# A change to a kernel

A Trainium2 kernel in Tile. Each change is traced through the code before it is run; then its result is given, and at the end why.

## The inputs

From the reference program:

~~~python
D_MODEL = 1024
BATCH = 1
SEQ = 512
DEPTH = 2
GRID_W = 64
CTX_LEN = 256
EPS = 1e-6
NEG = -1e30
Q_BLOCK = 128
ROPE_DIM = 64
ROPE_THETA = 10000.0
A_HEADS = 8
A_KV_HEADS = 2
A_HEAD_DIM = ROPE_DIM
A_WINDOW = 128
B_HEADS = 4
B_HEAD_DIM = ROPE_DIM
C_HEADS = 4
C_Q_RANK = 256
C_KV_RANK = 128
C_NOPE_DIM = 128
C_ROPE_DIM = ROPE_DIM
C_V_DIM = 128
D_HEADS = 8
D_HEAD_DIM = 64
D_WIN_ROWS = 8
D_WIN_COLS = 16
MIX_EVEN = A_HEADS * A_HEAD_DIM + B_HEADS * 2 * B_HEAD_DIM
MIX_ODD = C_HEADS * C_V_DIM + D_HEADS * D_HEAD_DIM
EVEN_SPLITS = (A_HEADS * A_HEAD_DIM, A_KV_HEADS * A_HEAD_DIM, A_KV_HEADS * A_HEAD_DIM, B_HEADS * 2 * B_HEAD_DIM, B_HEADS * 2 * B_HEAD_DIM, B_HEADS * 2 * B_HEAD_DIM, MIX_EVEN)
ODD_SPLITS = (C_Q_RANK, C_KV_RANK, C_ROPE_DIM, D_HEADS * D_HEAD_DIM, D_HEADS * D_HEAD_DIM, D_HEADS * D_HEAD_DIM, MIX_ODD)
IN_EVEN = sum(EVEN_SPLITS)
IN_ODD = sum(ODD_SPLITS)
HEAD_DIM = 64
LRU_WIDTH = 512
LRU_BLOCKS = 8
LRU_BLOCK = LRU_WIDTH // LRU_BLOCKS
def setup_inputs(seed=0):
    out = dict(first_inputs(seed))
    for name, value in second_inputs(seed + 1).items():
        if name != "x":
            out[name + "_2"] = value
    return out
def setup_inputs(seed=0):
    import zlib
    import numpy as np
    out = dict(_drawn_inputs(seed))
    spreads = {}
    factors = {'ev_norm_g': 6.452,
     'ev_b_ada': 2.707,
     'ev_a_sink': 8.0,
     'ev_b_lambda': 8.0,
     'ev_b_subln_g': 7.434,
     'od_norm_g': 8.0,
     'od_b_ada': 4.064,
     'od_c_q_norm_g': 8.0,
     'od_c_kv_norm_g': 8.0,
     'od_d_rpb': 8.0,
     'l0_norm_mix_2': 3.319,
     'l0_norm_ffn_2': 4.245,
     'l0_mod_b_2': 3.597,
     'l0_conv_b_2': 8.0,
     'l0_lru_ba_2': 8.0,
     'l0_lru_bx_2': 8.0,
     'l0_cmp_pe_k_2': 8.0,
     'l0_cmp_w1_k_2': 4.308,
     'l0_cmp_w2_k_2': 4.307,
     'l1_norm_mix_2': 5.349,
     'l1_norm_ffn_2': 4.345,
     'l1_mod_b_2': 5.687}
    for name, (base, spread) in spreads.items():
        noise = np.random.default_rng([zlib.crc32(name.encode()), seed]).standard_normal(out[name].shape)
        drawn = base * np.exp(spread * noise) if base else spread * noise
        out[name] = jnp.asarray(drawn.astype(out[name].dtype))
    for name, factor in factors.items():
        out[name] = (out[name] * factor).astype(out[name].dtype)
    return out
~~~

## The kernel

This version passes the check below. Parts that the changes do not touch are left out, as marked.

~~~python
import math
from contextlib import ExitStack
import numpy as np
import concourse.bass as bass
import concourse.tile as tile
from concourse import mybir
from concourse._compat import with_exitstack
F32 = mybir.dt.float32
F32R = mybir.dt.float32r
I32 = mybir.dt.int32
AF = mybir.ActivationFunctionType
ALU = mybir.AluOpType
AX = mybir.AxisListType
PSUM = bass.MemoryType.PSUM
P = 128
D = 1024
KT = D // P
S = 512
L = 256
NB = S // P
# ... lines 21 to 38 left out
class Net:
    def __init__(self, ctx, tc, d, out):
        self.ctx, self.tc, self.nc, self.d, self.out = ctx, tc, tc.nc, d, out
        self.flip, self.share = 0, 2
        self.chain = []
        self.fq, self.due, self.rate, self.pend = [], 0.0, 0.0, None
        self.pw = 772
        pool = lambda name, bufs, **kw: ctx.enter_context(tc.tile_pool(name=name, bufs=bufs, reuse_waits="tile", **kw))
        self.cp = pool("const", 1)
        self.wp = pool("w", 2)
# ... lines 49 to 56 left out
    def slot(self):
        return self.xp.tile([P, S], F32, tag="x", name="x")
    def S(self):
        return self.psS.tile([P, 1024], F32, tag="S", name="psS")
    def raw(self):
        return self.wp.tile([P, 1024], F32, tag="raw", name="raw", bufs=4)
    def T(self):
        return self.psM.tile([P, 512], F32, tag="M", name="psT")
# ... lines 65 to 71 left out
    def copy(self, out, in_):
        self.flip = (self.flip + 1) % self.share
        if self.flip:
            self.nc.scalar.activation(out, in_, AF.Copy)
        else:
            self.nc.vector.tensor_copy(out, in_)
    def split(self, t, h, l, scale=1.0):
        nc = self.nc
        nc.scalar.activation(h, t, AF.Copy, scale=scale)
        if scale == 1.0:
            nc.vector.tensor_sub(l, t, h.bitcast(F32))
        else:
            nc.vector.scalar_tensor_tensor(l, t, scale, h.bitcast(F32), op0=ALU.mult, op1=ALU.subtract)
    def loadw(self, ap):
        n = ap.shape[-1]
        raw = self.raw()
        self.nc.sync.dma_start(out=raw[:, :n], in_=ap)
        H = self.wp.tile([P, 1024], F32R, tag="WH", name="WH")
        Lo = self.wp.tile([P, 1024], F32R, tag="WL", name="WL")
        self.split(raw[:, :n], H[:, :n], Lo[:, :n])
        return H, Lo
    def mm3(self, out, lhs, rhs, start, stop):
        mm = self.nc.tensor.matmul
        (lh, ll), (rh, rl) = lhs, rhs
        mm(out, lhsT=lh, rhs=rh, start=start, stop=False)
        mm(out, lhsT=lh, rhs=rl, start=False, stop=False)
        mm(out, lhsT=ll, rhs=rh, start=False, stop=stop)
    def proj(self, outs, w, hs, m=P, nk=KT, k0=0, total=KT):
        H, Lo = w
        for k in range(nk):
            lhs = (H[:, k * m:(k + 1) * m], Lo[:, k * m:(k + 1) * m])
            for o, h in zip(outs, hs):
                hh, hl = h[k0 + k]
                self.mm3(o, lhs, (hh, hl), start=(k0 + k == 0), stop=(k0 + k == total - 1))
    def rsqrt(self, ss, n, inv_d):
        v = self.sp.tile([P, 8], F32, tag="nv", name="nv")[:, :n]
        self.nc.vector.tensor_scalar(v, ss, inv_d, EPS, op0=ALU.mult, op1=ALU.add)
        return self.newton(v)
    def newton(self, v):
# ... lines 111 to 115 left out
        nc.vector.tensor_scalar(y.bitcast(I32), y.bitcast(I32), -1, 0x5F3759DF, op0=ALU.mult, op1=ALU.add)
        for _ in range(3):
            nc.vector.tensor_mul(t, y, y)
            nc.vector.scalar_tensor_tensor(t, t, -0.5, v, op0=ALU.mult, op1=ALU.mult)
            nc.vector.scalar_tensor_tensor(y, t, 1.5, y, op0=ALU.add, op1=ALU.mult)
        return y
    def bcast_rows(self, out, y, n):
        for b in range(n):
            self.nc.tensor.matmul(out[:, b * P:(b + 1) * P], lhsT=y[:, b:b + 1].to_broadcast([P, P]), rhs=self.ident,
                                  start=True, stop=True)
    def sumsq(self, acc, k, x, c0):
        nc = self.nc
        n = x.shape[-1]
        a = acc[:, c0:c0 + n]
        if k == 0:
            nc.scalar.activation(a, x, AF.Square)
        else:
            sq = self.slot()[:, :n]
            nc.scalar.activation(sq, x, AF.Square)
            nc.vector.tensor_add(a, a, sq)
    def colsum(self, acc):
        nb = acc.shape[-1] // P
        ss = self.T()[:, :nb]
        for b in range(nb):
            self.nc.tensor.matmul(ss[:, b:b + 1], lhsT=acc[:, b * P:(b + 1) * P], rhs=self.ones, start=True, stop=True)
        return ss
    def rstd_rows(self, acc, inv_d):
        n = acc.shape[-1]
        y = self.rsqrt(self.colsum(acc), n // P, inv_d)
        bc = self.S()[:, :n]
        self.bcast_rows(bc, y, n // P)
        return bc
    def htiles(self, n, pool=None, tag="h"):
        p = pool or self.hnp
        return [[p.tile([P, n], F32R, tag=tag, name=tag) for _ in range(2)] for _ in range(KT)]
    def scaled(self, k, x, bc, s, sh, out, c0, perm=False):
        nc = self.nc
        n = bc.shape[-1]
        sl = slice(c0, c0 + n)
        t = self.slot()[:, :n]
        h, l = (o[:, sl] for o in out[k])
        v = (lambda a: a.rearrange("p (r c) -> p r c", r=8)) if perm else (lambda a: a)
        o = t.rearrange("p (c r) -> p r c", r=8) if perm else t
        nc.vector.scalar_tensor_tensor(o, v(x[:, sl]), s[:, k:k + 1], v(bc), op0=ALU.mult, op1=ALU.mult)
        b = sh[:, k:k + 1]
        if k % 2:
            nc.scalar.activation(t, t, AF.Identity, bias=b)
            nc.scalar.activation(h, t, AF.Copy)
            nc.gpsimd.tensor_sub(l, t, h.bitcast(F32))
        else:
            nc.scalar.activation(h, t, AF.Identity, bias=b)
            nc.vector.scalar_tensor_tensor(l, t, b, h.bitcast(F32), op0=ALU.add, op1=ALU.subtract)
    def norm_chain(self, xs, acc, c0, n, s, sh, out, perm=False):
        st = {}
        def rstd():
            st["y"] = self.rsqrt(self.colsum(acc[:, c0:c0 + n]), n // P, 1.0 / D)
        def rows():
            st["bc"] = self.S()[:, :n]
            self.bcast_rows(st["bc"], st["y"], n // P)
        return [rstd, rows] + [lambda k=k: self.scaled(k, xs[k], st["bc"], s, sh, out, c0, perm) for k in range(KT)]
    def link(self, n=1):
        for _ in range(min(n, len(self.chain))):
            self.chain.pop(0)()
    def flush(self):
        self.link(len(self.chain))
    def out_proj(self, wload, whole, split, last, update, done, total=KT, early=None):
        def chunk(m, sel):
            pre = early if m == 0 else None
            outs = []
            for i, (key, n, _) in enumerate(sel):
                outs.append((key, pre["ps"] if pre and not i else (self.S() if i else self.M())[:, :n]))
            k0 = 0
            for w, nk in [(pre["w"], KT)] if pre else wload(m):
                for k in range(nk):
                    lhs = tuple(a[:, k * P:(k + 1) * P] for a in w)
                    for i, ((_, o), (_, _, y)) in enumerate(zip(outs, sel)):
                        if not (pre and not i and k < pre["k"]):
                            self.mm3(o, lhs, y[k0 + k], start=(k0 + k == 0), stop=(k0 + k == total - 1))
                    if k % 2:
                        self.link()
                k0 += nk
            for key, o in outs:
                update(m, key, o)
        for m in range(KT - last):
            chunk(m, whole)
        for p in split:
            for m in range(KT - last, KT):
                chunk(m, [p])
            self.flush()
            self.chain = done(p[0])
    def early(self, wap, y, k):
        st = {"k": k}
        def part(j):
            if not j:
                st["w"] = self.loadw(wap)
# ... lines 211 to 213 left out
    def silu_cols(self, name, cols):
        nc = self.nc
        st = self.cp.tile([P, KT, 32], F32, tag=name, name=name)
        nc.gpsimd.memset(st, 0.0)
        for i, c in enumerate(cols):
            th = self.sp.tile([P, 8], F32, tag="th", name="th")
            nc.scalar.activation(th, self.vec(c), AF.Tanh, scale=0.5)
            nc.vector.scalar_tensor_tensor(th, th, 1.0, self.vec(c), op0=ALU.add, op1=ALU.mult)
            nc.vector.tensor_scalar(st[:, :, i], th, 0.5, None, op0=ALU.mult)
        return st
    def gemv(self, pre, chunks):
        nc = self.nc
        first = pre in ("ev", "od")
        W = self.d[pre + ("_w_ada" if first else "_mod_w")]
        st, ncond, dst = (self.st1, 2, self.mods[pre]) if first else (self.st2, 1, self.mods[pre])
        bias = self.vec(pre + ("_b_ada" if first else "_b"))
        def item(m):
# ... lines 231 to 233 left out
            for k in range(KT):
# ... lines 235 to 241 left out
            self.copy(self.gsb[:, i * P:(i + 1) * P], ps)
            if i == 3:
                self.gpend = lambda sb=self.gsb: tail(m - 3, sb)
        def tail(m, sb):
            tr = self.T()
            for i in range(4):
                nc.tensor.transpose(tr[:, i * P:(i + 1) * P], sb[:, i * P:(i + 1) * P], self.ident)
            v = tr.rearrange("p (c j r) -> p c r j", c=4, j=4)[:, :, 0:ncond, :]
            o = dst[:, m:m + 4, :]
            nc.vector.tensor_reduce(out=o, in_=v, op=ALU.add, axis=AX.X)
            nc.vector.tensor_add(o, o, bias[:, m:m + 4].unsqueeze(2).to_broadcast([P, 4, ncond]))
        return [(0.55, lambda m=m: item(m)) for m in chunks]
    def gtail(self):
        if self.gpend is not None:
            self.gpend()
            self.gpend = None
    def queue(self, *work):
        for c, fs in work:
            fs = fs if isinstance(fs, list) else [fs]
            self.fq += [(c / len(fs), f) for f in fs]
# ... lines 262 to 336 left out
        p = self.ap.tile([P, self.pw], F32, tag="P", name="P")
# ... lines 338 to 348 left out
        p = self.ap.tile([P, self.pw], F32, tag="P", name="P")
# ... lines 350 to 353 left out
    def pv(self, items):
# ... lines 355 to 359 left out
        for g in range(0, len(items), 4):
            grp = items[g:g + 4]
            n = len(grp) * P
            tr = self.T()
# ... lines 364 to 378 left out
    def parts(self, wap, groups, sink, m=P):
        st = {}
        def part(i, j, n):
            h, c0 = groups[i]
            if not j:
                if not i:
                    st["w"] = self.loadw(wap)
                st["ps"] = self.M()[:m, :h[0][0].shape[-1]]
            k = KT // n
            for kk in range(j * k, j * k + k):
                lhs = tuple(w[:, kk * m:(kk + 1) * m] for w in st["w"])
                self.mm3(st["ps"], lhs, h[kk], start=(kk == 0), stop=(kk == KT - 1))
            self.link(2)
            if j == n - 1:
                sink(c0, st["ps"])
        out = []
        for i, (h, _) in enumerate(groups):
            t = h[0][0].shape[-1]
            n = t // P
            out.append((0.01015 * t, [lambda i=i, j=j, n=n: part(i, j, n) for j in range(n)]))
        return out
    def tok_v(self, outs, wname, hs, res):
        st = {}
        def part(half, tb, kh):
# ... lines 403 to 409 left out
            H, Lo = st["w"][kh]
# ... lines 411 to 421 left out
    def setup(self):
        nc, d, cp = self.nc, self.d, self.cp
        self.vecs = cp.tile([P, NV], F32, tag="vecs", name="vecs")
        nc.sync.dma_start(out=self.vecs, in_=d["vecs"])
        self.ident = cp.tile([P, P], F32, tag="ident", name="ident")
# ... lines 427 to 429 left out
        self.big = cp.tile([P, 1], F32, tag="big", name="big")
# ... lines 431 to 433 left out
        tile = lambda n, w, c: cp.tile([P, w, c], F32, tag=n, name=n)
        self.mods = {"ev": tile("evmod", 24, 2), "od": tile("odmod", 24, 2), "l0": tile("l0mod", 48, 1), "l1": tile("l1mod", 48, 1)}
    def even(self):
        nc, d, tc = self.nc, self.d, self.tc
        self.x_es = self.ctx.enter_context(ExitStack())
        with ExitStack() as es:
            pool = lambda name, bufs: es.enter_context(tc.tile_pool(name=name, bufs=bufs, reuse_waits="tile"))
# ... lines 441 to 443 left out
            self.xp = self.y_es.enter_context(tc.tile_pool(name="tmp", bufs=6, reuse_waits="tile"))
            self.yp = self.y_es.enter_context(tc.tile_pool(name="y32", bufs=8, reuse_waits="tile"))
            xc = []
            for k in range(KT):
# ... lines 448 to 450 left out
                xc.append(t)
            acc, cacc = self.slot(), self.slot()
            for k in range(KT):
                self.sumsq(acc, k, xc[k][:, :S], 0)
# ... lines 455 to 467 left out
            self.chain = (self.norm_chain([t[:, :S] for t in xc], acc, 0, S, s0, mod[:, 0:8, 0], hx)
                          + self.norm_chain([t[:, S:] for t in xc], cacc, 0, L, s1, mod[:, 0:8, 1], hc))
            self.flush()
            yx, yc, early = self.even_attn(hx, hc, mod)
            self.y_es.close()
            self.xp = self.x_es.enter_context(tc.tile_pool(name="x", bufs=13, side="right", reuse_waits="tile"))
            self.cx_es = ExitStack()
            cxp = self.cx_es.enter_context(tc.tile_pool(name="cx", bufs=8, reuse_waits="tile"))
            acc, cacc = self.slot(), cxp.tile([P, L], F32, tag="cacc", name="cacc", bufs=1)
            self.x, self.ctx_x = [None] * KT, [None] * KT
# ... lines 478 to 481 left out
            def wload(m):
                yield self.loadw(d["ev_w_out"][m]), KT
            def update(m, key, ps):
                if key == "x":
                    x = self.x[m] = self.slot()
                    nc.sync.dma_start(out=x, in_=d["x"][m])
                    nc.vector.scalar_tensor_tensor(x, ps, mod[:, 16 + m, 0:1], x, op0=ALU.mult, op1=ALU.add)
                    self.sumsq(acc, m, x, 0)
                else:
                    cx = self.ctx_x[m] = cxp.tile([P, L], F32, tag="cx", name="cx")
                    nc.sync.dma_start(out=cx, in_=d["ctx"][m])
                    nc.vector.scalar_tensor_tensor(cx, ps, mod[:, 16 + m, 1:2], cx, op0=ALU.mult, op1=ALU.add)
                    self.sumsq(cacc, m, cx, 0)
            def done(key):
                if key == "x":
                    self.hx = self.htiles(S)
                    return self.norm_chain(self.x, acc, 0, S, s0, om[:, 0:8, 0], self.hx, perm=True)
                self.hc = self.htiles(L, self.hcp, "hc")
                return self.norm_chain(self.ctx_x, cacc, 0, L, s1, om[:, 0:8, 1], self.hc)
            gx, gc = ("x", S, yx), ("c", L, yc)
            self.out_proj(wload, [gx, gc], [gx, gc], 4, update, done, early=early)
            self.mark("ev_ctx", self.ctx_x)
            self.mark("ev_x", self.x)
            return self.odd()
    def even_attn(self, hx, hc, mod):
        nc, d, tc = self.nc, self.d, self.tc
        yp = self.yp
        self.y32 = []
        hs = [(hx, 0), (hc, S)]
        hs_tok = [(hx, tb * P) for tb in range(NB)] + [(hc, tb * P) for tb in range(L // P)]
        with ExitStack() as es:
            pool = lambda name, bufs, e=es: e.enter_context(tc.tile_pool(name=name, bufs=bufs, reuse_waits="tile"))
            self.ap = pool("attn", 6)
            tpool = pool("evt", 2)
# ... lines 516 to 522 left out
            def roped(c0, ps):
                if c0 >= S:
                    return ps
                t = tpool.tile([P, S], F32, tag="t", name="t")
                self.rope(t, ps, c0, False)
                return t
            def q_parts(key, wap):
                def sink(c0, ps):
                    if not c0:
                        R[key, "st"] = self.stacks(qp, S + L)
                    self.stack(R[key, "st"], roped(c0, ps), c0, 0.125)
                return self.parts(wap, hs, sink)
            def k_parts(key, wap, kp):
# ... lines 536 to 541 left out
                return self.parts(wap, hs, sink)
            def g_parts(key, wap):
# ... lines 544 to 549 left out
                return self.parts(wap, hs, sink)
# ... lines 551 to 560 left out
            def v_sink(c0, ps):
                n = ps.shape[-1]
                t = tpool.tile([P, S], F32, tag="t", name="t")[:, :n]
                nc.scalar.activation(t, ps, AF.Copy)
                tr = self.T()
                for c in range(n // P):
                    nc.tensor.transpose(tr[:, c * P:(c + 1) * P], t[:, c * P:(c + 1) * P], self.ident)
                self.copy(va[:, c0 // P:(c0 + n) // P, :], tr[:, :n])
            self.queue(*k_parts("A", wi[0], kpA), *self.parts(wi[1], hs, v_sink))
            for j in range(2):
                self.queue(*q_parts(("A", j), wi[2 + 2 * j]), *g_parts(("A", j), wi[3 + 2 * j]))
# ... lines 572 to 681 left out
            def b_norm(y, ss, r0):
                r = self.rsqrt(ss, NB + 2, 1.0 / P)
                nc.vector.tensor_mul(r, r, r0)
                bc = self.S()[:, :S + L]
# ... lines 686 to 697 left out
            for h in range(4):
# ... lines 699 to 706 left out
                for n in range(NB + 2):
                    a = b_first(h, n)
                    self.step(lambda h=h, n=n, y=y, ss=ss, r0=r0, a=a: b_second(h, n, y, ss, r0, *a))
                    if n == 2 and prev:
                        b_norm(*prev)
                        if h == 3:
                            ysplit(6)
                            early, work = self.early(d["ev_w_out"][0], yx, 7)
# ... lines 715 to 728 left out
        p = self.ap.tile([P, self.pw], F32, tag="P", name="P")
# ... lines 730 to 734 left out
        nc.scalar.activation(e, nsink, AF.Exp, bias=m, scale=-1.0)
        nc.vector.tensor_add(l, l, e)
        return p
    def odd(self):
        nc, d, tc, c1 = self.nc, self.d, self.tc, self.c1
        with ExitStack() as es:
            pool = lambda name, bufs, e=es: e.enter_context(tc.tile_pool(name=name, bufs=bufs, reuse_waits="tile"))
# ... lines 742 to 747 left out
            tpool = pool("odt", 2, esM)
# ... lines 749 to 752 left out
            hs = [(hx, 0), (hc, S)]
# ... lines 754 to 764 left out
            def small_norm(srcs, gains, n, dim, tag):
                acc = self.ap.tile([P, self.pw], F32, tag="P", name="P")[:, :n]
# ... lines 767 to 771 left out
                bc = self.rstd_rows(acc, 1.0 / dim)
# ... lines 773 to 780 left out
            ckv = self.ap.tile([P, self.pw], F32, tag="P", name="P")[:, :S + L]
# ... lines 782 to 888 left out
            def q_parts(j, wap):
                def sink(_, ps):
                    R["q", j] = self.stacks(qp, S)
                    self.stack(R["q", j], ps, 0, 0.125)
                return self.parts(wap, hs[:1], sink)
# ... lines 894 to 915 left out
            def d_first(j, n):
# ... lines 917 to 920 left out
                for i in range(2):
# ... lines 922 to 932 left out
                    pr.append(self.soft_masked(s_, mk, w, ls[:, i:i + 1], self.big))
                    self.tick()
                return lo, hi, w, ls, pr
            def d_second(j, n, lo, hi, w, ls, pr):
                rs = self.sp.tile([P, 2], F32, tag="r", name="r")
                nc.vector.reciprocal(rs, ls)
                loc = list(range(lo // P, hi // P))
# ... lines 940 to 942 left out
                for i in range(2):
                    h = 2 * j + i
                    nc.vector.tensor_scalar(pr[i][:, :w], pr[i][:, :w], rs[:, i:i + 1], None, op0=ALU.mult)
                    for ci, c in enumerate(ch):
                        items[i].append((pr[i][:, ci * P:(ci + 1) * P], vd[c][:, h * 64:h * 64 + 64],
# ... lines 948 to 951 left out
            def ysplit(i):
                a = [self.hp.tile([P, S], F32R, tag="h", name="h") for _ in range(2)]
                nc.scalar.activation(a[0], self.yo[i], AF.Copy)
                (nc.vector if i == 7 else nc.gpsimd).tensor_sub(a[1], self.yo[i], a[0].bitcast(F32))
                yx.append(a)
            self.queue(*self.tok_v(vd, "od_w_vd", [(hx, tb * P) for tb in range(NB)] + [(hc, tb * P) for tb in range(L // P)],
                                   R), *d_parts(0))
            for j in range(4):
                self.need(R, 4 + j)
                self.queue(*self.mix(d_parts(j + 1) if j < 3 else [], gv[24 + 6 * j:30 + 6 * j]))
# ... lines 962 to 965 left out
                for n in range(NB):
                    a = d_first(j, n)
                    self.step(lambda j=j, n=n, a=a: d_second(j, n, *a))
                    if j == 3 and not n:
                        ysplit(6)
                        early, work = self.early(d["od_w_out"][0], yx, 7)
                        self.queue(work)
# ... lines 973 to 976 left out
            esD.close()
        return yx, early
    def odd_out(self, yx, early):
        nc, d, tc = self.nc, self.d, self.tc
        mod = self.mods["od"]
        with ExitStack() as es:
            self.cp = self.x_es.enter_context(tc.tile_pool(name="const2", bufs=1, side="right", reuse_waits="tile"))
            fg = self.vec("fin1")
            mods = self.second_mods("l0")
            self.accs = self.cp
            fs = self.cp.tile([P, KT], F32, tag="fs", name="fs")
            nc.vector.tensor_mul(fs, mods[0], fg)
            accp = es.enter_context(tc.tile_pool(name="acco", bufs=1, reuse_waits="tile"))
            acc, facc = (accp.tile([P, S], F32, tag=f"acc{i}", name=f"acc{i}") for i in range(2))
            ry = lambda a, r0, nr: a.rearrange("p (c r) -> p c r", r=8)[:, :, r0:r0 + nr]
            def wload(m):
                yield self.loadw(d["od_w_out"][m]), KT
            def update(m, key, ps):
                c0, n = key
                xn = self.x[m][:, c0:c0 + n]
                v = xn.rearrange("p (r c) -> p c r", c=64)
                nc.vector.scalar_tensor_tensor(v, ps.rearrange("p (c r) -> p c r", c=64), mod[:, 16 + m, 0:1], v,
                                               op0=ALU.mult, op1=ALU.add)
                self.sumsq(facc, m, xn, c0)
                sq = self.slot()[:, :n]
                nc.scalar.activation(sq, xn, AF.Square, scale=fg[:, m:m + 1])
                a = acc[:, c0:c0 + n]
                if m:
# ... lines 1005 to 1008 left out
            def done(key):
# ... lines 1010 to 1012 left out
                def rstd():
                    v = self.sp.tile([P, 8], F32, tag="nv", name="nv")
                    e = self.sp.tile([P, 4], F32, tag="fq", name="fq")[:, :nb]
                    F, A = self.colsum(facc[:, c0:c0 + n]), self.colsum(acc[:, c0:c0 + n])
                    nc.vector.tensor_scalar(v[:, :nb], F, 1.0 / D, EPS, op0=ALU.mult, op1=ALU.add)
                    nc.vector.tensor_scalar(e, F, EPS / D, EPS * EPS, op0=ALU.mult, op1=ALU.add)
                    nc.vector.scalar_tensor_tensor(v[:, nb:2 * nb], A, 1.0 / D, e, op0=ALU.mult, op1=ALU.add)
                    y = self.newton(v[:, :2 * nb])
                    st["f"], st["y"] = y[:, :nb], y[:, nb:]
                def rows():
                    st["bc"] = self.S()
                    self.bcast_rows(st["bc"][:, :n], st["y"], nb)
                    self.bcast_rows(st["bc"][:, 512:512 + n], st["f"], nb)
                def one(k):
                    self.scaled(k, self.x[k], st["bc"][:, :n], fs, mods[1], self.h, c0)
                    x = self.x[k][:, c0:c0 + n]
                    nc.vector.scalar_tensor_tensor(x, x, fg[:, k:k + 1], st["bc"][:, 512:512 + n], op0=ALU.mult, op1=ALU.mult)
                return [rstd, rows] + [lambda k=k: one(k) for k in range(KT)]
            half = [((c0, 256), 256, [tuple(ry(a, c0 // 64, 4) for a in f) for f in yx]) for c0 in (0, 256)]
            whole = [((0, S), S, yx)]
            self.out_proj(wload, whole, half, 4, update, done, early=early)
            self.l0mods = mods
    def ffn(self, pre, h, gate, done):
        nc, d, tc = self.nc, self.d, self.tc
        NF = 22
        with ExitStack() as es:
            fp = es.enter_context(tc.tile_pool(name=pre + "ffn", bufs=2 * (NF - KT), reuse_waits="tile"))
            pieces = self.htiles(S, self.hp) + [[fp.tile([P, S], F32R, tag="p", name="p") for _ in range(2)]
                                                for _ in range(NF - KT)]
            def hidden(f, c0, n):
                hs = self.cut(h, c0, n)
                def mul(out, w):
                    w = self.loadw(w)
                    for k in range(KT):
                        self.mm3(out, tuple(a[:, k * P:(k + 1) * P] for a in w), hs[k], start=(k == 0), stop=(k == KT - 1))
# ... lines 1048 to 1050 left out
                mul(pg, d[pre + "_wg"][f])
                sg = self.slot()[:, :n]
                nc.scalar.activation(sg, pg, AF.Silu)
                pu = self.S()[:, :n]
                mul(pu, d[pre + "_wu"][f])
                nc.vector.tensor_mul(sg, sg, pu)
                self.split(sg, *(a[:, c0:c0 + n] for a in pieces[f]))
            for c0 in (0, 256):
                for f in range(2):
                    hidden(f, c0, 256)
                self.flush()
            for f in range(2, NF):
                hidden(f, 0, S)
            self.res_out(lambda m: ((self.loadw(d[pre + "_wd"][m][:, k0 * P:min(k0 + 8, NF) * P]), min(8, NF - k0))
                                    for k0 in range(0, NF, 8)), pieces, gate, 1, done, NF)
    def res_out(self, wload, ys, gate, last, done, total=KT, early=None):
        nc = self.nc
        acc = self.accs.tile([P, S], F32, tag="acc", name="acc")
        def update(m, key, ps):
            c0, n = key
            x = self.x[m][:, c0:c0 + n]
            nc.vector.scalar_tensor_tensor(x, ps, gate[:, m:m + 1], x, op0=ALU.mult, op1=ALU.add)
            self.sumsq(acc, m, x, c0)
        part = lambda c0, n: ((c0, n), n, self.cut(ys, c0, n))
        self.out_proj(wload, [part(0, S)], [part(0, 256), part(256, 256)], last, update, lambda key: done(acc, *key), total,
                      early)
    def norm_to(self, s, sh):
        hs = []
        def done(acc, c0, n):
            if not c0:
                hs.extend(self.htiles(S))
            return self.norm_chain(self.x, acc, c0, n, s, sh, hs)
        return hs, done
    def second_mods(self, pre):
        mod = self.mods[pre]
        sm = self.scale_cols(pre + "sm", self.vec(pre + "_nm"), mod, 8, 0)
        sf = self.scale_cols(pre + "sf", self.vec(pre + "_nf"), mod, 32, 0)
        m = lambda i: mod[:, 8 * i:8 * i + 8, 0]
        return sm, m(0), m(2), sf, m(3), m(5)
    def layer0(self, odd):
        nc, d, tc = self.nc, self.d, self.tc
        self.pw = 512
        self.hnp = self.ctx.enter_context(tc.tile_pool(name="hn", bufs=16, reuse_waits="tile"))
        self.odd_out(*odd)
        caus = self.caus = self.cp.tile([P, 512], F32, tag="caus", name="caus")
# ... lines 1096 to 1098 left out
        with ExitStack() as es:
            pool = lambda name, bufs: es.enter_context(tc.tile_pool(name=name, bufs=bufs, reuse_waits="tile"))
            self.ap = pool("attn0", 7)
            cp = pool("c0", 1)
            tpool = pool("t0", 2)
# ... lines 1104 to 1107 left out
            hs = [(h, 0)]
            R = {}
            w2k = cp.tile([P, P], F32, tag="w2k", name="w2k")
            w2v = cp.tile([P, 64], F32, tag="w2v", name="w2v")
            nc.sync.dma_start(out=w2k, in_=d["w2_k"])
            nc.sync.dma_start(out=w2v, in_=d["w2_v"])
            cmk = cp.tile([P, NB, 31], F32, tag="cmk", name="cmk")
            nc.sync.dma_start(out=cmk, in_=d["mask_cmp"])
            pe = {}
            for nm in "kv":
                pe[nm] = cp.tile([P, 16], F32, tag="pe" + nm, name="pe" + nm)
# ... lines 1119 to 1132 left out
            def cmp_hidden(nm):
# ... lines 1134 to 1142 left out
                z = cp.tile([P, 62], F32, tag="z" + nm, name="z" + nm)
                nc.scalar.activation(z.rearrange("p (g i) -> p g i", g=2), pz, AF.Copy)
                R["g" + nm] = cp.tile([P, 62], F32, tag="gz" + nm, name="gz" + nm)
                self.gelu2(R["g" + nm], z, 62)
            def cmp_out(nm):
                gz = R["g" + nm]
                if nm == "k":
                    ps = self.M()[:, :62]
                    nc.tensor.matmul(ps, lhsT=w2k, rhs=gz, start=True, stop=True)
                    kc = cp.tile([P, 2, 32], F32, tag="kc", name="kc")
                    nc.gpsimd.memset(kc[:, :, 31:32], 0.0)
                    nc.vector.tensor_copy(kc[:, :, 0:31], ps.rearrange("p (g i) -> p g i", g=2))
                    R["kc"] = [cp.tile([P, 2, 32], F32R, tag=f"kc{i}", name=f"kc{i}") for i in range(2)]
                    self.split(kc, R["kc"][0], R["kc"][1], 0.5)
                else:
# ... lines 1158 to 1161 left out
                    R["vc"] = cp.tile([31, 2, 64], F32, tag="vcm", name="vcm")
# ... lines 1163 to 1166 left out
                        R["k" + nm] = self.dups(kp, S)
                    self.dup(R["k" + nm], ps, c0)
                    if c0 + ps.shape[-1] == S:
                        self.spread(R["k" + nm])
                return sink
            def v_sink(nm):
                def sink(_, ps):
                    R["v" + nm] = self.tok_major(cp, tpool, ps, "v" + nm)
                return sink
            def gate_sink(_, ps):
                tg = tpool.tile([P, S], F32, tag="t", name="t")[:24]
                nc.scalar.activation(tg, ps, AF.Tanh, scale=0.5)
                tr = self.T()
                for n in range(NB):
                    nc.tensor.transpose(tr[:, n * 24:n * 24 + 24], tg[:, n * P:(n + 1) * P], self.ident[:24, :24])
                R["gt"] = cp.tile([P, NB, 8, 3], F32, tag="gts", name="gts")
                nc.vector.tensor_scalar(R["gt"].rearrange("p n h c -> p (n h c)"), tr[:, :96], 1.0, 0.5,
                                        op0=ALU.add, op1=ALU.mult)
            def q_parts(j):
                def sink(_, ps):
                    R["q", j] = self.stacks(qp, S)
                    self.stack(R["q", j], ps, 0, 0.125)
                return self.parts(wi[6 + j], hs, sink)
            gv = self.gemv("l1", range(48))
            lru = self.lru_parts(hs, wi, pool, ys)
            for c0 in (0, 256):
                hh = [(self.cut(h, c0, 256), c0)]
                self.queue(*self.parts(wi[2], hh, k_sink("s")), *self.parts(wi[3], hh, k_sink("w")),
                           *self.parts(wi[0], hh, cmp_sink("k")), *self.parts(wi[1], hh, cmp_sink("v")), (0.0, self.flush))
            self.queue((1.7, lambda: cmp_hidden("k")), (1.7, lambda: cmp_hidden("v")),
                       *self.parts(wi[4], hs, v_sink("s")), (0.2, lambda: cmp_out("k")),
                       *self.parts(wi[5], hs, v_sink("w")), (0.2, lambda: cmp_out("v")),
                       *self.parts(d["l0_w_gts"], hs, gate_sink, m=24), *q_parts(0), (1.2, lambda: self.nsa_cmp(0, R, cmk, tpool)))
            for j in range(4):
                self.need(R, j)
                nxt = lru[3 * j:3 * j + 3]
                if j < 3:
                    nxt[1:1] = [*q_parts(j + 1), (1.2, lambda j=j: self.nsa_cmp(j + 1, R, cmk, tpool))]
                self.queue(*self.mix(nxt, gv[12 * j:12 * j + 12]))
                if j == 3:
                    early, work = self.early(d["l0_w_out"][0], ys, 7)
                    self.queue(work)
                self.nsa_pair(j, R, ys[4 + j])
            self.step(None)
            self.drain()
            self.mark("l0_y", [a for a, _ in ys])
            hf, done = self.norm_to(sf, shf)
            self.res_out(lambda m: [(self.loadw(d["l0_w_out"][m]), KT)], ys, gm, 4, done, early=early)
        self.mark("l0_mix", self.x)
        self.l1mods = self.second_mods("l1")
        self.h, done = self.norm_to(*self.l1mods[:2])
        self.ffn("l0", hf, gf, done)
        self.mark("l0", self.x)
    def tok_major(self, pool, tpool, ps, tag):
        nc = self.nc
        t = tpool.tile([P, S], F32, tag="t", name="t")
        nc.scalar.activation(t, ps, AF.Copy)
        tr = self.T()
        for c in range(NB):
            nc.tensor.transpose(tr[:, c * P:(c + 1) * P], t[:, c * P:(c + 1) * P], self.ident)
        v = pool.tile([P, NB, P], F32, tag=tag, name=tag)
        nc.vector.tensor_copy(v.rearrange("p c e -> p (c e)"), tr)
        return v
    def gelu2(self, out, z, n):
        nc = self.nc
        t = self.slot()[:, :n]
        nc.scalar.activation(t, z, AF.Square)
        nc.vector.tensor_scalar(t, t, GELU_C * 0.044715, GELU_C, op0=ALU.mult, op1=ALU.add)
        nc.vector.tensor_mul(t, t, z)
        nc.scalar.activation(t, t, AF.Tanh)
        nc.vector.scalar_tensor_tensor(out, t, 1.0, z, op0=ALU.add, op1=ALU.mult)
    def lru_parts(self, hs, wi, pool, ys):
        nc, d = self.nc, self.d
        lp = pool("lru", 1)
# ... lines 1241 to 1244 left out
        nc.scalar.activation(s[0], s[0], AF.Ln, bias=self.ones, scale=1.0)
# ... lines 1246 to 1256 left out
        st = {}
        def conv(c, ps):
            ax = lp.tile([P, S + 3], F32, tag="ax", name="ax")
            nc.gpsimd.memset(ax[:, 0:3], 0.0)
            nc.scalar.activation(ax[:, 3:], ps, AF.Copy)
            xc = lp.tile([P, S], F32, tag="xc", name="xc")
            nc.vector.tensor_scalar(xc, ax[:, 0:S], cw[:, 0, c:c + 1], self.vec("conv_b")[:, c:c + 1],
                                    op0=ALU.mult, op1=ALU.add)
            for k in range(1, 4):
                nc.vector.scalar_tensor_tensor(xc, ax[:, k:k + S], cw[:, k, c:c + 1], xc, op0=ALU.mult, op1=ALU.add)
            st[c] = ax, xc
        def recur(c):
            ax, xc = st[c]
            th = []
            for i in range(2):
# ... lines 1272 to 1274 left out
                nc.scalar.activation(t, pg, AF.Tanh, scale=0.5, bias=hb[:, 4 * i + c:4 * i + c + 1])
                th.append(t)
            t, u = th
            a = lp.tile([P, S], F32, tag="a", name="a")
            nc.scalar.activation(a, t, AF.Exp, scale=nsp4[:, c:c + 1], bias=nsp4[:, c:c + 1])
            nc.scalar.activation(t, t, AF.Tanh, scale=sp4[:, c:c + 1], bias=sp4[:, c:c + 1])
            a2 = self.slot()
            nc.vector.tensor_mul(a2, a, a)
            nc.vector.scalar_tensor_tensor(t, a2, 1.0, t, op0=ALU.add, op1=ALU.mult)
            nc.scalar.activation(t, t, AF.Sqrt, scale=0.25)
            nc.gpsimd.memset(t[:, 0:1], 0.5)
            nc.vector.scalar_tensor_tensor(u, u, 1.0, xc, op0=ALU.add, op1=ALU.mult)
            nc.vector.tensor_mul(u, u, t)
            nc.vector.tensor_tensor_scan(t, a, u, 0.0, op0=ALU.mult, op1=ALU.add)
            st[c] = ax, t
        def close(c, ps):
# ... lines 1291 to 1294 left out
            self.split(g2, ys[c][0], ys[c][1])
        out = []
        for c in range(4):
            out += self.parts(wi[10 + 2 * c], hs, lambda _, ps, c=c: conv(c, ps))
            out.append((1.7, lambda c=c: recur(c)))
            out += self.parts(wi[11 + 2 * c], hs, lambda _, ps, c=c: close(c, ps))
        return out
    def nsa_cmp(self, j, R, cmk, tpool):
        nc = self.nc
        g = j // 2
        qs, (kch, kcl) = R["q", j], R["kc"]
        mm = nc.tensor.matmul
        ps = self.M()[:, :NB * 2 * 32].rearrange("p (n i c) -> p n i c", n=NB, i=2)
        for n in range(NB):
            for i in range(2):
                q = qs[i][:, n * P:(n + 1) * P]
                mm(ps[:, n, i, :], lhsT=q, rhs=kch[:, g, :], start=True, stop=False)
                mm(ps[:, n, i, :], lhsT=q, rhs=kcl[:, g, :], start=False, stop=True)
        pc = tpool.tile([P, NB, 2, 31], F32, tag="pc", name="pc")
        mx = self.sp.tile([P, NB, 2], F32, tag="cmx", name="cmx")
        for i in range(2):
            nc.vector.tensor_add(pc[:, :, i, :], ps[:, :, i, 0:31], cmk)
        nc.vector.tensor_reduce(out=mx, in_=pc, op=ALU.max, axis=AX.X)
        nc.vector.tensor_scalar(mx, mx, -BIG, None, op0=ALU.max)
        bc = lambda a: a.unsqueeze(3).to_broadcast([P, NB, 2, 31])
        nc.vector.tensor_sub(pc, pc, bc(mx))
        nc.scalar.activation(pc, pc, AF.Exp)
        lc = self.sp.tile([P, NB, 2], F32, tag="clc", name="clc")
        nc.vector.tensor_reduce(out=lc, in_=pc, op=ALU.add, axis=AX.X)
        nc.vector.tensor_scalar(lc, lc, 1e-30, None, op0=ALU.max)
        nc.vector.reciprocal(lc, lc)
        nc.vector.tensor_mul(lc, lc, R["gt"][:, :, 2 * j:2 * j + 2, 0])
        nc.vector.tensor_mul(pc, pc, bc(lc))
        R["pc", j] = pc
        R[j] = True
    def nsa_pair(self, j, R, y):
# ... lines 1331 to 1350 left out
        def second(n, w, ls, pr):
# ... lines 1352 to 1356 left out
            tr = self.T()[:31, :2 * P]
# ... lines 1358 to 1377 left out
    def layer1(self):
# ... lines 1379 to 1381 left out
        with ExitStack() as es:
            pool = lambda name, bufs: es.enter_context(tc.tile_pool(name=name, bufs=bufs, reuse_waits="tile"))
            self.ap = pool("attn1", 6)
            cp = pool("c1", 1)
            tpool = pool("t1", 2)
# ... lines 1387 to 1390 left out
            hs = [(h, 0)]
            R = {}
            wx = cp.tile([P, NB, 8], F32, tag="wx", name="wx")
            def ki_sink(c0, ps):
# ... lines 1395 to 1398 left out
                wt = tpool.tile([P, S], F32, tag="t", name="t")[64:72, :n]
                nc.scalar.activation(wt, ps[64:72], AF.Copy, scale=8.0 ** -0.5)
                tr = self.T()[:, :n // 16]
                for b in range(n // P):
                    nc.tensor.transpose(tr[:, b * 8:b * 8 + 8], wt[:, b * P:(b + 1) * P], self.ident[64:72, 64:72])
                nc.vector.tensor_copy(wx[:, c0 // P:(c0 + n) // P, :].rearrange("p n h -> p (n h)"), tr)
                if c0 + n == S:
                    self.spread(R["ki"])
            idx = {n: cp.tile([P, (n + 1) * P], F32, tag=f"idx{n}", name=f"idx{n}") for n in range(1, NB)}
# ... lines 1408 to 1413 left out
            def idx_part(j):
                for i in range(2):
                    hd = 2 * j + i
                    for n in range(1, NB):
# ... lines 1418 to 1420 left out
                        rl = tpool.tile([P, S], F32, tag="rl", name="rl", bufs=3)[:, :w]
                        nc.scalar.activation(rl, s_, AF.Relu, scale=0.125)
                        prev = self.caus[:, 512 - w:] if hd == 0 else idx[n]
                        nc.vector.scalar_tensor_tensor(idx[n], rl, wx[:, n, hd:hd + 1], prev, op0=ALU.mult, op1=ALU.add)
# ... lines 1425 to 1435 left out
            def v_sink(_, ps):
                R["v"] = self.tok_major(cp, tpool, ps, "vt")
            def q_parts(j):
                def sink(_, ps):
                    R["q", j] = self.stacks(qp, S)
                    self.stack(R["q", j], ps, 0, 0.125)
                    R[j] = True
                return self.parts(wi[6 + j], hs, sink)
            for c0 in (0, 256):
                hh = [(self.cut(h, c0, 256), c0)]
                self.queue(*self.parts(d["l1_w_ki"], hh, ki_sink, m=72), *self.parts(wi[0], hh, qi_sink(0)),
                           *self.parts(wi[1], hh, qi_sink(1)), *self.parts(wi[2], hh, qi_sink(2)), (0.0, self.flush))
            self.queue((2.0, lambda: idx_part(0)), *self.parts(wi[3], hs, qi_sink(3)),
                       (2.0, lambda: idx_part(1)), (2.0, lambda: idx_part(2)))
            self.queue(*self.parts(wi[4], hs, k_sink), (2.0, lambda: idx_part(3)), *self.parts(wi[5], hs, v_sink))
            self.queue(*q_parts(0), *q_parts(1))
            self.need(R, 1)
            def first(n, j):
                w = (n + 1) * P
                ls = self.sp.tile([P, 2], F32, tag="l", name="l")
                sc = self.S()
                pr = []
                for i in range(2):
                    s_ = sc[:, 512 * i:512 * i + w]
                    self.scores(s_, R["q", j][i][:, n * P:(n + 1) * P], R["k"][j // 4], 0, w)
                    pr.append(self.soft_masked(s_, masks[n], w, ls[:, i:i + 1], self.big))
                    self.tick()
                return w, ls, pr
            def second(n, j, w, ls, pr):
# ... lines 1465 to 1470 left out
                for i in range(2):
                    nc.vector.tensor_scalar(pr[i][:, :w], pr[i][:, :w], rs[:, i:i + 1], None, op0=ALU.mult)
                    for c in range(n + 1):
                        items[i].append((pr[i][:, c * P:(c + 1) * P], R["v"][:, c, g * 64:g * 64 + 64],
                                         O[64 * i:64 * i + 64, :], c == 0, c == n))
                self.pv([it for z in zip(*items) for it in z])
                self.split(O, ys[j][0][:, sl], ys[j][1][:, sl])
            for j in range(2, 8):
                self.queue(*q_parts(j))
            self.rate = 2.0
            for n in range(NB):
                if n < NB - 1:
# ... lines 1483 to 1490 left out
            hf, done = self.norm_to(sf, shf)
            self.res_out(lambda m: [(self.loadw(d["l1_w_out"][m]), KT)], ys, gm, 4, done)
        self.mark("l1_mix", self.x)
        fg = self.vec("fin2")
        def done(acc, c0, n):
            sl = slice(c0, c0 + n)
            st = {}
            def rstd():
                st["bc"] = self.rstd_rows(acc[:, sl], 1.0 / D)
            def one(m):
                t = self.slot()[:, :n]
                nc.vector.scalar_tensor_tensor(t, self.x[m][:, sl], fg[:, m:m + 1], st["bc"], op0=ALU.mult, op1=ALU.mult)
                nc.sync.dma_start(out=self.out[m][:, sl], in_=t)
            return [rstd] + [lambda m=m: one(m) for m in range(KT)]
        self.ffn("l1", hf, gf, done)
        self.flush()
# ... lines 1507 to 1520 left out
def _layout(i):
# ... lines 1522 to 1544 left out
    parts = [ka, va]
# ... lines 1546 to 1570 left out
    parts = [ckv, cq] + [blk(g, j) for j in range(4)]
# ... lines 1572 to 1594 left out
    for pre in ("l0", "l1"):
# ... lines 1596 to 1602 left out
    parts = [kc, vc, ks, kw, vs, vw, q]
# ... lines 1604 to 1638 left out
~~~

## The check

Each version is built for the chip and then run in the instruction-level simulator with its race detector on. The run must end, and the outputs must be finite and agree with the reference within bounds. A version can fail by a data race, a semaphore race, a deadlock, NaN or inf, wrong values, a read of memory that it has not written, or a refusal by the build. The simulator fills memory that was never written with NaN and refuses most reads of bytes that still belong to an earlier tile. Tile gives a tile its slot at its first write; tiles of one tag take their slots in the order in which the code first writes them, while other ready work may be reordered; a deadlock over slots is found when the kernel is built.

## Change 1, to the kernel above

~~~diff
--- before.py
+++ after.py
@@ -499,7 +499,7 @@
                 self.hc = self.htiles(L, self.hcp, "hc")
                 return self.norm_chain(self.ctx_x, cacc, 0, L, s1, om[:, 0:8, 1], self.hc)
             gx, gc = ("x", S, yx), ("c", L, yc)
-            self.out_proj(wload, [gx, gc], [gx, gc], 4, update, done, early=early)
+            self.out_proj(wload, [gx, gc], [gx, gc], 8, update, done, early=early)
             self.mark("ev_ctx", self.ctx_x)
             self.mark("ev_x", self.x)
             return self.odd()
~~~

### Trace

1. There is one hunk, in `even`. The `last` argument of `out_proj` goes from 4 to 8. It touches the loop bounds of `out_proj`, and with them the number of `loadw` calls (tags `raw`, `WH`, `WL`), the PSUM tiles of tags `M` and `S`, and the order of `update` and `done`.

2. Loop bounds. `for m in range(KT - last): chunk(m, whole)` was range(4) and is now range(0), so no joint chunk runs. `for m in range(KT - last, KT): chunk(m, [p])` was m = 4..7 and is now m = 0..7, first with p = gx, then with p = gc. Each key still gets m = 0..7 once. The `sumsq` at m == 0 still initialises `acc` and `cacc` before the adds, and `self.x` and `self.ctx_x` are full before their `done`.

3. Is the early state still consumed once? `pre = early if m == 0 else None` tests m alone. Before, m = 0 occurred only in `whole`, where i = 0 was gx and i = 1 was gc. Now m = 0 occurs twice: chunk(0, [gx]) and chunk(0, [gc]).

4. chunk(0, [gx]): `outs` takes `pre["ps"][:, :512]`. `self.early(d["ev_w_out"][0], yx, 7)` sets `st = {"k": k}`, so k = 0..6 are skipped. At k = 7, mm3 runs with start False and stop True. `update(0, "x", ...)` reads the complete x projection. This is correct.

5. chunk(0, [gc]): i is 0 again, so the output is `pre["ps"][:, :256]`, the same PSUM tile. The guard `pre and not i and k < pre["k"]` skips k = 0..6 for yc, although the early work was built from yx. Only k = 7 runs, with `start=(k0 + k == 0)` False. By the Trainium skill's PSUM page, a matmul without `first_mm` adds where the written bit is set. The x group left those bits set. By that page the result on a chip is x's projection of columns 0..255 plus the single yc term of k = 7. The proper value is the sum of eight yc terms.

6. Does something else fail first, such as the early tile losing its slot? A tile is released only after all its accessors, so `pre["ps"]` and `pre["w"]` live until chunk(0, [gc]). Would that exhaust `WH`/`WL`, with two slots by `pool("w", 2)`? One is pinned during x's m = 1..7, and the other serves each load in turn. The first norm in `even` holds `acc` and `cacc` from six slots across fourteen `sq` tiles, so slots come from a free set. No cycle shows.

7. PSUM tag `M`: one tile is pinned while x's chunks each need one more. `self.chain` was already flushed and stays empty through the x pass. In chunk(0, [gc]), `link` at k = 1 runs `rstd`, whose `colsum` takes one `T()` beside the pinned tile. Two slots suffice. The count of `psM` is in omitted lines.

8. Race on that tile? VectorE reads x's `ps` in `update`, then TensorE writes it at k = 7 of gc. Both go through the same tile, so the dependency is tracked and ordered. The bytes are written, so there is no NaN and no unwritten read. The operands are legal: [128, 256] fp32 lies within one bank.

9. The norm chain order: `done("x")` now links while gc's chunks run, as it did before for m = 4..7. It reads `self.x` and `acc`, which the gc updates do not write. In the x pool of 13, eight x tiles and `acc` leave four for `sq` and the temporaries. This closes.

10. Reach of the fault: `cx` for m = 0 becomes `ps * mod[:, 16, 1:2] + ctx`, so 128 of the 1024 context channels are wrong. `sumsq(cacc, 0, cx, 0)` carries that into every context token's norm. `self.hc` then feeds the odd block's context keys and values (`hs = [(hx, 0), (hc, S)]`, and `tok_v` with hc), which the x tokens attend to. The error is finite and is as large as the projection itself, not a rounding difference.

11. Weighing: the reuse of the early PSUM tile for the context is certain on every schedule and raises no hardware error. A slot cycle would be met earlier, but the printed allocations argue against it. The forecast is a finished run with finite, wrong outputs.

Verdict before the run: it gives wrong values (chance of passing: 3 in 100).

### Result

The version was refused by the build.

~~~text
AssertionError: matmul output free dimension mismatch: expected 256 (rhs free dimension), but got 512
  line 502, in even: self.out_proj(wload, [gx, gc], [gx, gc], 8, update, done, early=early)
  line 203, in out_proj: chunk(m, [p])
  line 193, in chunk: self.mm3(o, lhs, y[k0 + k], start=(k0 + k == 0), stop=(k0 + k == total - 1))
  line 96, in mm3: mm(out, lhsT=lh, rhs=rh, start=start, stop=False)
~~~

## Trying a fix

The message says that a moving operand 256 columns wide met an output of 512. With `last` = 8, `whole` never runs and chunk(0, ...) runs for [gx] and again for [gc]. `pre = early if m == 0 else None` gives both the early state. In `outs`, `[:, :n]` binds only to the `self.S()`/`self.M()` branch, so gc receives the uncut 512-column `pre["ps"]` against yc's 256 columns, first at k = 7. Step 5 found the reuse but took the tile as cut to 256. Cutting it would only leave x's partial sums in the tile that the context takes. The repair must limit the early state to the group it was built for, `whole[0]`, so gc opens its own tile, loads its weights and sums all eight terms. No other printed call passes `last` = 8.

~~~diff
--- before.py
+++ after.py
@@ -181,5 +181,5 @@
     def out_proj(self, wload, whole, split, last, update, done, total=KT, early=None):
         def chunk(m, sel):
-            pre = early if m == 0 else None
+            pre = early if m == 0 and sel[0] is whole[0] else None
             outs = []
             for i, (key, n, _) in enumerate(sel):
~~~

chunk(0, [gx]) still takes the early tile, since `gx` is the same tuple in both lists; chunk(0, [gc]) goes through `wload(0)` and a fresh `M` tile, starting at k = 0. Calls with a joint m = 0 chunk are unchanged. The early weights are now released after x's first chunk, which eases the two `WH`/`WL` slots. The risk left is a slot order in omitted pools, now that x's norm chain links beside context chunks 0 to 3; the printed counts speak against it. Chance of passing: 88 in 100.

The patched version passed the check.

The pass confirms that tying the early state to `whole[0]` cures the fault, though the patched version was not run on a chip. The split of all eight `m` stays, and no order is added; the context group loads block 0 itself. The forecast's "context chunks 0 to 3" should read 0 to 2: x's chain has ten items and each chunk links four. Its "x's partial sums" should read x's complete sums, since x's group has ended with its k = 7 before the context's first chunk. Carrying the owner's key in the state `early` returns should serve too (not run).

## Why change 1 failed

Two rules decide the case. In Python, a slice after the parenthesis of `a if c else (...)[:, :n]` belongs to the `else` arm alone, so the early tile keeps its full width. By the message, the build wants a matmul output as wide in its free dimension as the moving operand.

Before the change, m = 0 came only in the joint chunk. There gc was entry i = 1 and took `self.S()[:, :256]`, and the early arm went only to gx, for which the early work was built and whose width is that of the tile. The lines that open the early tile are left out; its 512 columns are read from the message.

On a chip. The build refuses this version, so no program exists and nothing reaches a chip.

The trace in hindsight. Steps 3 and 5 found the right place: `chunk(0, [gc])` picks up the early state of x. Step 4 wrote that `outs` takes `pre["ps"][:, :512]`, harmless for gx, and step 5 carried this on as `[:, :256]`, which is false. What the trailing slice binds to was not checked.

Step 8 then called the operands legal as "[128, 256] fp32", but the output was 512 wide. Steps 10 and 11 describe wrong values that no run reached, since the build stopped first. On a chip they would follow if the tile were cut to the context's width with the reuse left in (not run). The patched version removes the reuse, and its pass bears out steps 2 and 9 as far as no slot cycle appeared with the split at eight; in it the early tile and weights are held only through x's first chunk, so the longer holds of steps 6 and 7 were not tested.

To carry over. When a change lets a special-case tile serve a second group of another width, parse the exact expression that picks the output, including which arm of a conditional a trailing slice binds to, and compare its columns with the rhs before reasoning about values.
